# A change to a kernel

A Trainium2 kernel in raw Bass. Each change is traced through the code before it is run; then its result is given, and at the end why.

## The inputs

From the reference program:

~~~python
D_MODEL = 1024
BATCH = 1
SEQ = 512
DEPTH = 1
MEM_LEN = 256
D_MIX = D_MODEL
SSD_DIM = D_MIX // 2
SSD_HEAD_DIM = 64
SSD_HEADS = SSD_DIM // SSD_HEAD_DIM
SSD_GROUPS = 2
SSD_STATE = 64
CONV_K = 4
CHUNK = 128
SB_DIM = D_MIX - SSD_DIM
SB_HEAD_DIM = 64
SB_HEADS = SB_DIM // SB_HEAD_DIM
Q_BLOCK = 128
XA_HEADS = 4
XA_HEAD_DIM = 128
XA_DIM = XA_HEADS * XA_HEAD_DIM
D_FF = 4 * D_MODEL
EPS = 1e-5
GN = SSD_GROUPS * SSD_STATE
CONV_DIM = SSD_DIM + 2 * GN
IN_DIM = SSD_DIM + CONV_DIM + SSD_HEADS + 3 * SB_DIM
DEPTH_2 = 2
CHUNK_2 = 64
N_META = 16
N_MIXERS = 2
EPS_2 = 1e-6
GLA_HEADS = 4
GLA_KEY = D_MODEL // 2
GLA_DK = GLA_KEY // GLA_HEADS
GLA_DV = D_MODEL // GLA_HEADS
GLA_GATE_RANK = 16
GLA_TAU = 16.0
GLA_IN = 2 * GLA_KEY + 2 * D_MODEL
ATT_HEADS = 8
ATT_HEAD_DIM = D_MODEL // ATT_HEADS
KV_LATENT = 256
IDX_HEADS = 8
IDX_DIM = 64
TOPK_MAX = 256
DSA_IN = ATT_HEADS * ATT_HEAD_DIM + KV_LATENT + IDX_HEADS * IDX_DIM + IDX_DIM + IDX_HEADS
REL_BUCKETS = 32
def setup_inputs(seed=0):
    out = dict(first_inputs(seed))
    for name, value in second_inputs(seed + 1).items():
        if name != "x":
            out[name + "_2"] = value
    return out
def setup_inputs(seed=0):
    import zlib
    import numpy as np
    out = dict(_drawn_inputs(seed))
    spreads = {}
    factors = {'norm_xa_g': 8.0, 'norm_mem_g': 6.289, 'dsa_g_kv_2': 4.302}
    for name, (base, spread) in spreads.items():
        noise = np.random.default_rng([zlib.crc32(name.encode()), seed]).standard_normal(out[name].shape)
        drawn = base * np.exp(spread * noise) if base else spread * noise
        out[name] = __import__('jax').numpy.asarray(drawn.astype(out[name].dtype))
    for name, factor in factors.items():
        out[name] = (out[name] * factor).astype(out[name].dtype)
    return out
~~~

## The kernel

This version passes the check below. Parts that the changes do not touch are left out, as marked.

~~~python
from contextlib import ExitStack
import numpy as np
import concourse.bass as bass
from concourse import mybir
F32 = mybir.dt.float32
F32R = mybir.dt.float32r
ALU = mybir.AluOpType
ACT = mybir.ActivationFunctionType
AX = mybir.AxisListType
P = 128
D = 1024
KD = D // P
S1 = 512
META = 16
T2 = S1 + META
# ... lines 16 to 93 left out
def build(nc, weights, x_t, mem_t, meta_t, cols, consts, w_a2b, rel_t, rel_dram, w_sums, out):
# ... lines 95 to 97 left out
    with ctx:
# ... lines 99 to 103 left out
        def sem(name):
            if name not in sems:
                sems[name] = ctx.enter_context(nc.semaphore(name))
            return sems[name]
# ... lines 108 to 145 left out
        aux = pb("aux", [P, 4, 512])
# ... lines 147 to 200 left out
        p_t = sb("p_t", [P, 2, 4, S1], scope=after_v)
# ... lines 202 to 233 left out
        p_meta_t = sb("p_meta_t", [META, 2, S1], scope=c_parts)
# ... lines 235 to 239 left out
        seen_bias = sb("seen_bias", [P, 2, sum(META + P * n for n in range(1, 5))], scope=phase)
# ... lines 241 to 266 left out
        def h_tile(k, n):
            return wide(h, k, n) if n == T2 else one(h, k, META, T2)
# ... lines 269 to 417 left out
        def pe_linear(pe, L, hi, lo, first=0, ready=None, after=None, k_banks=1, between=None, first_unit=0,
                      deep=False):
            def unit(j, i):
# ... lines 421 to 425 left out
                if L.token_major:
                    width = UNIT // L.kc
                    starts = [0, META, META + P, META + 2 * P, META + 3 * P] if L.n == T2 else \
# ... lines 429 to 492 left out
        def act_evacuate(act, L, tile, after=None):
# ... lines 494 to 501 left out
        def act_splits(act, L, after=None):
# ... lines 503 to 516 left out
        def dve_evacuate(dve, L, tile, after=None):
# ... lines 518 to 594 left out
        def act_residual(act, L, N, after=None, splits_from=0):
# ... lines 596 to 661 left out
        def pool_final(pool):
# ... lines 663 to 672 left out
            for t in (KD - 2, KD - 1):
                nc.gpsimd.tensor_tensor(h[:, t, META:T2], h[:, t, META:T2], scale_d[:, 0:S1], ALU.mult)\
# ... lines 675 to 702 left out
        def dve_final(dve):
# ... lines 704 to 710 left out
            for t in range(0, KD - 2, 2):
                dve.wait_ge(sem("out_gained"), t + 2)
                nc.vector.tensor_tensor(h[:, t:t + 2, META:T2], h[:, t:t + 2, META:T2],
# ... lines 714 to 785 left out
        def dve_root(dve, N):
            n = N.n + N.first
            dve.wait_ge(sem("square_root"), N.roots0 + 1)
            if len(N.slots) == 2:
# ... lines 790 to 792 left out
                for metas in (scale_d[:, 0:META], scale_tok[:, 0, 0:1]):
# ... lines 794 to 819 left out
            def sem(self, what):
                return sem(f"norm_{what}")
# ... lines 822 to 886 left out
        def h1(k):
            return h[:, k, META:T2]
# ... lines 889 to 899 left out
        TOK = [(0, META)] + [(META + P * i, P) for i in range(4)]
        l_mix = LaterNorm(S1, EPS1, 0, tile_of(h, S1, META), gain_of("g_mix"), tile_of(x_hi, S1), tile_of(x_lo, S1),
# ... lines 902 to 909 left out
        l_xa = LaterNorm(S1, EPS1, 0, tile_of(h, S1, META), gain_of("g_xa"), *v_parts(S1))
        l_ff = LaterNorm(S1, EPS1, 0, tile_of(h, S1, META), gain_of("g_ff"), *v_parts(S1), quad=True)
        l_mix0 = LaterNorm(S1, EPS2, META, tile_of(h, S1, META), lambda k: g_fin_mix0[:, bass.ds(k, 1)],
                           *v_parts(S1, META), slots=(0, 1), square_scale=gain_of("g_fin"), tokens=TOK)
        l_ffn0 = LaterNorm(T2, EPS2, 0, tile_of(h, T2), gain_of("g_ffn0"), *v_parts(T2), quad=True)
        l_mix1 = LaterNorm(T2, EPS2, 0, tile_of(h, T2), gain_of("g_mix1"), *v_parts(T2), tokens=TOK)
        l_ffn1 = LaterNorm(S1, EPS2, 0, tile_of(h, S1, META), gain_of("g_ffn1"), *v_parts(S1), quad=True)
        l_fin = LaterNorm(S1, EPS2, 0, tile_of(h, S1, META), None, None, None)
# ... lines 918 to 1210 left out
        def pool_mixed_add(pool, t):
            pool.wait_ge(sem("fill_taken"), WA_FILL + t + 1)
            nc.gpsimd.tensor_tensor(h[:, t, META:T2], h[:, t, META:T2], tmp[:, 2 + t % 2, 0:S1], ALU.add)\
# ... lines 1214 to 1455 left out
        def cross_logits(hd, t, n=1):
# ... lines 1457 to 1576 left out
        def dve_cross(dve):
# ... lines 1578 to 1590 left out
            def normalized(hd):
                dve.wait_ge(sem("xa_exp"), hd + 1)
                link(dve, nc.vector.reciprocal(x_stat[:, hd, 0, :], x_stat[:, hd, 2, :]))
                nc.vector.tensor_tensor(xp[:, hd % 2, :, :], xp[:, hd % 2, :, :],
                                        spread(x_stat[:, hd, 0, :], [P, 4, MEM]), ALU.mult).then_inc(sem("xa_p"), 1)
# ... lines 1596 to 1605 left out
            normalized(0)
# ... lines 1607 to 1609 left out
            normalized(1)
            taken(3)
            normalized(2)
# ... lines 1613 to 1615 left out
            normalized(3)
# ... lines 1617 to 1714 left out
        def act_relu2(act, L, after=None):
# ... lines 1716 to 1760 left out
        def dve_relu2(dve, L, after=None):
# ... lines 1762 to 1834 left out
        GCHUNK = [(0, 0, META)] + [(1 + c // 2, 64 * (c % 2), 64) for c in range(8)]
# ... lines 1836 to 1885 left out
        def dve_gla_projections(dve):
            def first_block_out():
                link(dve, nc.vector.reciprocal(rstd[:, META:T2], rstd[:, META:T2]))
                for t in range(KD):
                    ins = nc.vector.scalar_tensor_tensor(h[:, t, META:T2], h[:, t, META:T2], param("g_fin", t),
                                                         rstd[:, META:T2], ALU.mult, ALU.mult)
# ... lines 1892 to 1940 left out
        GSPLIT = META + 2 * P
# ... lines 1942 to 2098 left out
        def act_swiglu(act, L, after=None):
# ... lines 2100 to 2135 left out
        def dve_swiglu(dve, L, after=None):
# ... lines 2137 to 2243 left out
        KEYS = [META + P * n for n in range(5)]
        BLOCK = [(0, META)] + [(META + P * i, P) for i in range(4)]
# ... lines 2246 to 2338 left out
        def pool_latent_lo(pool):
            for c in range(2):
                pool.wait_ge(sem("c_hi"), c + 1)
                nc.gpsimd.tensor_tensor(c_lo[:, c, :], c_t[:, c, :], c_hi[:, c, :].bitcast(F32), ALU.subtract)\
                    .then_inc(sem("c_lo"), 1)
        def act_keys_values(act):
            act_evacuate(act, DK, lambda j, i, m, s: nc.scalar.activation(
                half(k_all[:, m, :]), psum_tile(s, T2), ACT.Copy))
            nc.scalar.preload_act_table(ACT.Exp)
            act_evacuate(act, DV, lambda j, i, m, s: nc.scalar.activation(
                v_all[0:TOK[m][1], m, :].rearrange("p (x n) -> p x n", x=2), lin[s][0:TOK[m][1], :, :], ACT.Copy),
                after={(0, 4): lambda: [act_exp(act, 0, n) for n in (1, 2)]})
        HEADS = 8
        SEEN_AT = [0] + [sum(KEYS[1:n]) for n in TILES]
        def logits_in(n):
            return (None, lin[0][:, 0, 0:KEYS[1]], lin[0][:, 0, KEYS[1]:KEYS[1] + KEYS[2]],
                    lin[0][:, 1, 0:KEYS[3]], lin[1][:, :, 0:HALF])[n]
        def first_logits_in(n):
            return (None, aux[:, 0, 0:KEYS[1]], aux[:, 0, KEYS[1]:KEYS[1] + KEYS[2]],
                    aux[:, 1, 0:KEYS[3]])[n]
        def seen(hd, n):
            return seen_bias[:, hd % 2, SEEN_AT[n]:SEEN_AT[n] + KEYS[n]]
        def pool_bias_load(pool, hd):
            shifted = bass.AP(tensor=rel_dram.tensor, offset=hd * P * VEC + P - 1, ap=[[VEC - 1, P], [1, T2]])
            pool.dma_start(rel_bias[:, hd % 2, :], shifted).then_inc(sem(f"bias_loaded{hd % 2}"), 16)
        def pool_bias_first(pool):
            pool.wait_ge(sem("rel_kept"), 16)
            pool_bias_load(pool, 0)
            pool_bias_load(pool, 1)
        def seen_sum(eng, hd, n):
            at = REL0 - BLOCK[n][0]
            return eng.tensor_tensor(seen(hd, n), rel_bias[:, hd % 2, at:at + KEYS[n]], scores_of(n), ALU.add)
        def pool_attend(pool):
            pool.wait_ge(sem("at_logits_read"), 3)
            for hd in range(1, HEADS):
                pool.wait_ge(sem(f"bias_loaded{hd % 2}"), 16 * (hd // 2 + 1))
                for n in TILES:
                    if hd == 1:
                        pool.wait_ge(sem("masks_ready"), n)
                    else:
                        pool.wait_ge(sem("at_logits_read"), 4 * (hd - 1) + n - 2)
                    seen_sum(nc.gpsimd, hd, n).then_inc(sem("seen_ready"), 1)
                if hd == 1:
                    pool.wait_ge(sem("at_logits_read"), 4)
                    pool_bias_load(pool, 2)
                if hd + 2 < HEADS:
                    pool.wait_ge(sem("seen_ready"), 4 * hd)
                    pool_bias_load(pool, hd + 2)
        def pe_first_logits(pe):
            slot, before, _ = AQ.tile(0, 0, 0)
            pe.wait_ge(sem(f"lin_taken{slot}"), before + 1)
            slot, before, _ = DK.tile(0, 0, 0)
            pe.wait_ge(sem(f"lin_taken{slot}"), before + 1)
            for n in (1, 2, 3):
                mm = nc.tensor.matmul(first_logits_in(n), aq_t[:, 0, queries(n)], k_all[:, 0, 0:KEYS[n]],
                                      start=True, stop=True)
                if n > 1:
                    mm.then_inc(sem("at_logits"), 2 if n == 2 else 1)
        def pe_attend(pe):
            def logits(hd, tiles):
                if hd:
                    pe.wait_ge(sem("at_logits_read"), 4 * (hd - 1) + tiles[-1])
                for n in tiles:
                    for x, (a, b) in enumerate(((0, HALF), (HALF, T2)) if n == 4 else ((0, KEYS[n]),)):
                        o = logits_in(n)[:, x, :] if n == 4 else logits_in(n)
                        mm = nc.tensor.matmul(o, aq_t[:, hd, queries(n)], k_all[:, hd, a:b], start=True, stop=True)
                mm.then_inc(sem("at_logits"), len(tiles))
            def turned(hd, n):
                m = 4 * hd + n - 1
                pe.wait_ge(sem("at_p"), m + 1)
                if m >= 2:
                    pe.wait_ge(sem("at_pt"), m - 1)
                if hd and n == 1:
                    pe.wait_ge(sem("at_meta_pt"), hd)
                for b in range(n + 1):
                    k0, kn = BLOCK[b]
                    o = aux[0:kn, 3, queries(n)] if b == 0 else aux[:, 1 + n % 2, queries(b)]
                    mm = nc.tensor.transpose(o, tmp[:, n - 1, k0:k0 + kn], const("ident"))
                mm.then_inc(sem("at_turned"), 1)
            def mix(hd, blocks):
                d = slice(hd * P, hd * P + P)
                if blocks[0] == 0:
                    pe.wait_ge(sem("at_meta_pt"), hd + 1)
                    if hd:
                        pe.wait_ge(sem("at_lo"), hd)
                for b in blocks:
                    if b == 0:
                        nc.tensor.matmul(aux[:, 0, :], v_all[0:META, 0, d], p_meta_t[:, hd % 2, :],
                                         start=True, stop=False)
                        continue
                    q0 = (b - 1) * P
                    mm = nc.tensor.matmul(aux[:, 0, q0:S1], v_all[:, b, d], p_t[:, hd % 2, b - 1, q0:S1],
                                          start=False, stop=(b == 4))
                if blocks[-1] == 4:
                    mm.then_inc(sem("at_o"), 1)
            pe.wait_ge(sem("lin_taken1"), DV.tiles_end // 2)
            logits(0, (4,))
            for hd in range(HEADS):
                more = hd + 1 < HEADS
                turned(hd, 1)
                if hd == 0:
                    wait_taken(pe, DV)
                if more:
                    logits(hd + 1, (1, 2))
                if hd == 0:
                    pe.wait_ge(sem("at_logits_read"), 3)
                turned(hd, 2)
                if hd:
                    mix(hd - 1, (0, 1))
                turned(hd, 3)
                if more:
                    logits(hd + 1, (3,))
                if hd:
                    mix(hd - 1, (2, 3, 4))
                turned(hd, 4)
                if more:
                    logits(hd + 1, (4,))
            mix(HEADS - 1, (0, 1, 2, 3, 4))
        def act_exp(act, hd, n):
            act.wait_ge(sem("at_max"), 4 * hd + n)
            t, st = tmp[:, n - 1, 0:KEYS[n]], at_stat[:, n - 1, :]
            nc.scalar.activation(t, t, ACT.Exp, bias=st[:, 1:2], accum_out=st[:, 2:3])\
                .then_inc(sem("at_exp"), 1)
        def act_attend(act):
            def exp(hd, n):
                act_exp(act, hd, n)
            def turned(hd, n):
# ... lines 2466 to 2478 stand in the diff
            exp(0, 3)
            exp(0, 4)
            for hd in range(HEADS):
                more = hd + 1 < HEADS
                turned(hd, 1)
                turned(hd, 2)
                if more:
                    exp(hd + 1, 1)
                turned(hd, 3)
                if more:
                    exp(hd + 1, 2)
                if hd:
                    output(hd - 1)
                turned(hd, 4)
                if more:
                    exp(hd + 1, 3)
                    exp(hd + 1, 4)
            output(HEADS - 1)
        def dve_attend(dve):
            def biased(hd, n):
                m = 4 * hd + n - 1
                t, st = tmp[:, n - 1, 0:KEYS[n]], at_stat[:, n - 1, :]
                dve.wait_ge(sem("at_logits"), m + 1)
                if hd:
                    dve.wait_ge(sem("seen_ready"), m - 3)
                    dve.wait_ge(sem("at_turned"), m - 3)
                nc.vector.scalar_tensor_tensor(as_bank(t, n), (logits_in if hd or n == 4 else first_logits_in)(n),
                                               scale_tok[:, 2, n:n + 1],
                                               as_bank(seen(hd, n), n), ALU.mult, ALU.add)\
                    .then_inc(sem("at_logits_read"), 1)
                dve.wait_ge(sem("at_logits_read"), m + 1)
                nc.vector.tensor_reduce(st[:, 1:2], t, AX.X, ALU.max, negate=True).then_inc(sem("at_max"), 1)
            def normalized(hd, n):
                m = 4 * hd + n - 1
                t, st = tmp[:, n - 1, 0:KEYS[n]], at_stat[:, n - 1, :]
                dve.wait_ge(sem("at_exp"), m + 1)
                link(dve, nc.vector.reciprocal(st[:, 3:4], st[:, 2:3]))
                nc.vector.tensor_scalar(t, t, st[:, 3:4], None, ALU.mult).then_inc(sem("at_p"), 1)
            def output_lo(hd):
                dve.wait_ge(sem("at_hi"), hd + 1)
                nc.vector.tensor_tensor(x_lo[:, hd, 0:S1], aux[:, 0, :], x_hi[:, hd, 0:S1].bitcast(F32), ALU.subtract)\
                    .then_inc(sem("at_lo"), 1)
            dve.wait_ge(sem("bias_loaded0"), 16)
            for n in TILES:
                if n == 4:
                    normalized(0, 1)
                    normalized(0, 2)
                dve_mask(dve, n)
                dve.wait_ge(sem("masks_ready"), n)
                link(dve, seen_sum(nc.vector, 0, n))
# ... lines 2529 to 2536 stand in the diff
                if more:
                    biased(hd + 1, 2)
                normalized(hd, 4)
# ... lines 2540 to 2545 stand in the diff
                    biased(hd + 1, 4)
            output_lo(HEADS - 1)
        def act_dsa_projections(act):
            next_hi(act, KW, 0, 0)
            act_root(act, l_mix1)
            slot, before, n = KW.tile(0, 0, 0)
            act.wait_ge(sem("lin_done"), n + 1)
            nc.scalar.activation(half(wi_row[:, :]), lin[slot][64:72, :, 0:HALF], ACT.Copy, scale=W_IDX_SCALE)\
                .then_inc(sem("wi_row"), 1)
            act.wait_ge(sem(f"lin_taken{slot}"), before + 1)
            nc.scalar.activation(ki_hi[:, :], ki_t[:, :], ACT.Copy).then_inc(sem("ki_hi"), 1)
            for u in range(2):
                next_hi(act, QI, u, 0)
                for m in range(2):
                    t = 2 * u + m
                    slot, _, n = QI.tile(u, m, 0)
                    act.wait_ge(sem("lin_done"), n + 1)
                    nc.scalar.activation(qi_parts[0:64, 2 * t, :], lin[slot][0:64, 0, :], ACT.Copy)
                    nc.scalar.activation(qi_parts[64:128, 2 * t + 1, :], lin[slot][64:128, 0, :], ACT.Copy)\
                        .then_inc(sem("qi_hi"), 1)
        def dve_dsa_projections(dve):
            next_lo(dve, KW, 0, 0)
            dve_root(dve, l_mix1)
            slot, _, n = KW.tile(0, 0, 0)
            dve.wait_ge(sem("lin_done"), n + 1)
            dve.wait_ge(sem("wi_row"), 1)
            for r in (0, 64):
                ins = nc.vector.tensor_tensor(half(ki_t[r:r + 64, :]), lin[slot][0:64, :, 0:HALF],
                                              half(scale_d[0:64, :]), ALU.mult)
            ins.then_inc(sem(f"lin_taken{slot}"), 1)
            dve.wait_ge(sem("ki_hi"), 1)
            nc.vector.tensor_tensor(ki_lo[:, :], ki_t[:, :], ki_hi[:, :].bitcast(F32), ALU.subtract)\
                .then_inc(sem("ki_lo"), 1)
            def qi_lo(j, i, m, slot):
                t = 2 * (2 * i + j) + m
                dve.wait_ge(sem("qi_hi"), t + 1)
                nc.vector.tensor_tensor(qi_parts[64:128, 2 * t, :], lin[slot][0:64, 0, :],
                                        qi_parts[0:64, 2 * t, :].bitcast(F32), ALU.subtract)
                return nc.vector.tensor_tensor(qi_parts[0:64, 2 * t + 1, :], lin[slot][64:128, 0, :],
                                               qi_parts[64:128, 2 * t + 1, :].bitcast(F32), ALU.subtract)
            dve_evacuate(dve, QI, qi_lo)
        def dve_latent(dve, m):
            slot, _, n = C_.tile(0, m, 0)
            dve.wait_ge(sem("lin_done"), n + 1)
            nc.vector.tensor_tensor(half(c_t[:, m, :]), psum_tile(slot, T2), half(scale_d[:, :]), ALU.mult)\
                .then_inc(sem(f"lin_taken{slot}"), 1)
        def pool_stick(pool):
            def clear(N, sums_before):
                pool.wait_ge(sem("square_sums"), sums_before)
                nc.gpsimd.memset(squares[:, N.slots[0], :], 0.0).then_inc(sem("square_added"), 2)
            def add_square(N, t):
                pool.wait_ge(sem("square_added"), N.added0 + t)
                pool.wait_ge(sem("square"), N.squares0 + t + 1)
                acc = squares[:, N.slots[0], 0:N.n]
                nc.gpsimd.tensor_tensor(acc, acc, tmp[:, t % 2, 0:N.n], ALU.add).then_inc(sem("square_added"), 1)
            pool.wait_ge(sem("qk_scaled"), 4)
            pool.dma_start(rel_dram[:, 0:1, :], rel_vec.unsqueeze(1)).then_inc(sem("rel_row"), 16)
            pool.wait_ge(sem("square_added"), l_mem.added0 + l_mem.k)
            pool_sb_other(pool, 0)
            pool.wait_ge(sem("rel_row"), 16)
            pool.dma_start(rel_dram[:, 1:P, :], rel_dram[:, 0:1, :].broadcast_to([8, P - 1, VEC]))\
                .then_inc(sem("rel_kept"), 16)
            pool_sb_other(pool, 1)
            clear(l_ssd, l_mix.idx + 1)
            pool.wait_ge(sem("square_added"), l_ssd.added0)
            pool_sb_other(pool, 2)
            add_square(l_ssd, 0)
            add_square(l_ssd, 1)
            pool.wait_ge(sem("square_added"), l_ssd.added0 + 2)
            pool_sb_other(pool, 3)
            add_square(l_ssd, 2)
            add_square(l_ssd, 3)
            clear(l_sb, l_mem.idx + 1)
            pool.wait_ge(sem("square_added"), l_sb.added0)
            pool_sb_other(pool, 4)
            pool_sb_other(pool, 5)
            pool_sb_other(pool, 6)
            pool_mixed_add(pool, 0)
            add_square(l_sb, 0)
            pool_mixed_add(pool, 1)
# ... lines 2626 to 2642 left out
        def meta_tile(slot):
            return tmp[:, slot, 0:KD * META].rearrange("p (k t) -> p k t", k=KD)
        block = ctx.enter_context(nc.Block())
        @block.sync
        def _(sp):
            sp.dma_start(w_raw[:, 0, :], weights[0]).then_inc(sem("w_loaded0"), 16)
            for t in range(0, KD, 2):
                sp.dma_start(h[:, t:t + 2, META:T2], x_t[:, t:t + 2, :]).then_inc(sem(f"x_loaded{t}"), 16)
            sp.dma_start(cst[:, :, :], consts).then_inc(sem("consts_loaded"), 16)
            sp.dma_start(w_raw[:, 1, :], weights[1]).then_inc(sem("w_loaded1"), 16)
            sp.dma_start(h[:, :, 0:META], meta_t).then_inc(sem("meta_loaded"), 16)
            for unit in range(2, n_units):
                sp_unit(sp, unit)
            for t in range(0, KD, 2):
# ... lines 2657 to 2660 left out
                sp.dma_start(out[:, t:t + 2, :], h[:, t:t + 2, META:T2]).then_inc(sem("out_written"), 16)
            sp.wait_ge(sem("out_written"), 16 * KD // 2)
        @block.scalar
        def _(act):
# ... lines 2665 to 2683 left out
            nc.scalar.activation(v_hi[:, :, 0:META], meta_tile(2), ACT.Copy).then_inc(sem("meta_hi"), 1)
# ... lines 2685 to 2743 left out
        def _(dve):
# ... lines 2745 to 2770 left out
            metas = h[:, :, 0:META]
            nc.vector.tensor_tensor(meta_tile(2), metas, spread(gain_row("g_mix0"), [P, KD, META]), ALU.mult)\
# ... lines 2773 to 2775 left out
            nc.vector.tensor_reduce(squares[:, 1, 0:META], meta_tile(3).rearrange("p k t -> p t k"), AX.X, ALU.add)
            dve.wait_ge(sem("meta_hi"), 1)
            link(dve, nc.vector.tensor_tensor(v_lo[:, :, 0:META], meta_tile(2), v_hi[:, :, 0:META].bitcast(F32),
# ... lines 2779 to 2797 left out
        def _(pe):
# ... lines 2799 to 2814 left out
            pe_linear(pe, QI, v_hi, v_lo, first=META)
            pe_index_weights(pe)
            pe_linear(pe, C_, v_hi, v_lo, between=pe_index(pe))
            pe_linear(pe, AQ, v_hi, v_lo, first=META,
# ... lines 2819 to 2929 left out
~~~

## The check

Each version is built for the chip and then run in the instruction-level simulator with its race detector on. The run must end, and the outputs must be finite and agree with the reference within bounds. A version can fail by a data race, a semaphore race, a deadlock, NaN or inf, wrong values, a read of memory that it has not written, or a refusal by the build. The simulator fills memory that was never written with NaN and refuses most reads of bytes that still belong to an earlier tile. The race detector takes semaphore waits and drains, with what follows from them, as order. Queue order serves between TensorE's matmuls and transposes, except in the row-tile case below; on another engine it does not order a compute instruction's write after an earlier compute instruction's read, whatever the distance. It also counts as data races, when nothing orders them, two engines on one PSUM bank and 32-partition quadrant, reads included; two matmuls from different row tiles of one tiling mode into one bank and quadrant; and two Pool instructions in which different Q7 cores both read or both write the same 16 partitions, the cores being counted from each operand's start partition. A wait on an engine's compute instruction covers its earlier compute instructions. Most reads of SBUF or PSUM bytes last written under another tensor's name are refused, padding included.

## Change 1, to the kernel above

~~~diff
--- before.py
+++ after.py
@@ -2466,13 +2466,12 @@
                 act.wait_ge(sem("at_turned"), 4 * hd + n)
                 if hd >= 2 and n == 1:
                     act.wait_ge(sem("at_o"), hd - 1)
+                if n == 4:
+                    nc.scalar.activation(p_meta_t[:, hd % 2, :], aux[0:META, 3, :], ACT.Copy)\
+                        .then_inc(sem("at_meta_pt"), 1)
                 nc.scalar.activation(p_t[:, hd % 2, 0:n, queries(n)],
                                      aux[:, 1 + n % 2, 0:n * P].rearrange("p (b q) -> p b q", b=n), ACT.Copy)\
                     .then_inc(sem("at_pt"), 1)
-                if n == 4:
-                    act.wait_ge(sem("at_pt"), 4 * hd + 4)
-                    nc.scalar.activation(p_meta_t[:, hd % 2, :], aux[0:META, 3, :], ACT.Copy)\
-                        .then_inc(sem("at_meta_pt"), 1)
             def output(hd):
                 act.wait_ge(sem("at_o"), hd + 1)
                 nc.scalar.activation(x_hi[:, hd, 0:S1], aux[:, 0, :], ACT.Copy).then_inc(sem("at_hi"), 1)
@@ -2529,8 +2528,6 @@
                 biased(0, n)
             for hd in range(HEADS):
                 more = hd + 1 < HEADS
-                if hd:
-                    normalized(hd, 2)
                 if more:
                     biased(hd + 1, 1)
                 normalized(hd, 3)
@@ -2540,6 +2537,7 @@
                 if more:
                     biased(hd + 1, 3)
                     normalized(hd + 1, 1)
+                    normalized(hd + 1, 2)
                 if hd:
                     output_lo(hd - 1)
                 if more:
~~~

### Trace

1. Hunk 1, `turned(hd, n)` on ScalarE: for `n == 4` the copy `aux[0:META, 3, :]` to `p_meta_t[:, hd % 2, :]`, with its `at_meta_pt` increment, moves ahead of the `p_t` copy. `act.wait_ge(sem("at_pt"), 4 * hd + 4)` is removed. Hunk 2, DVE loop: `normalized(hd, 2)` leaves the head of each trip with `hd > 0`. Hunk 3: `normalized(hd + 1, 2)` is added after `normalized(hd + 1, 1)`. It touches `tmp[:, 1]`, `at_stat[:, 1]`, `at_exp` and `at_p`.

2. Hunks 2 and 3, order of `at_p`. Old order: (hd,3), (hd,4), (hd+1,1), then (hd+1,2) at the next trip. The new order is the same sequence. The prologue already issues `normalized(0, 1)` and `normalized(0, 2)`, and trip 0 never had the removed call. Trip 7 adds nothing because `more` is false. The count keeps its meaning.

3. Does the earlier `normalized(hd + 1, 2)` wait on something behind it? Trip 0: it needs `at_exp` >= 6. ScalarE reaches `exp(1, 2)` after `turned(0, 3)`, which needs `at_turned` 3. PE's `turned(0, 3)` needs `at_p` 3 from `normalized(0, 3)`, earlier on DVE, and `at_pt` 1. `exp(1, 2)` needs `at_max` 6 from `biased(1, 2)`, also earlier. Trip 3: `at_exp` >= 18 needs `turned(3, 3)`, hence `at_p` 15 from `normalized(3, 3)`, which is earlier. On PE before it, `mix(2, (0, 1))` needs `at_meta_pt` 3 and `at_lo` 2, both from earlier trips. Trip 6: `at_exp` >= 30 comes the same way. No cycle.

4. Bytes of `tmp[:, 1]`: the exp result is covered by the `at_exp` wait, and the previous head's transpose reads are closed before `biased(hd + 1, 2)` by `at_turned` >= 4·hd+2. The reciprocal still goes through `link`. Operands are unchanged in kind.

5. Hunk 1, PSUM side. The meta copy reads bank 3 after `at_turned` >= 4·hd+4, so all four transposes have landed. PE overwrites bank 3 only after `if hd and n == 1: pe.wait_ge(sem("at_meta_pt"), hd)`. The write to `p_meta_t[:, hd % 2]` follows the n == 1 wait `at_o` >= hd-1, which covers the mix of head hd-2. This part holds.

6. What did the removed wait give others? Previously `at_meta_pt` = hd+1 implied `at_pt` >= 4·hd+4, so all four `p_t` copies had landed. Now the increment sits on an instruction before the n == 4 `p_t` copy, and implies only `at_pt` >= 4·hd+3. The consumer is `mix`, which has `pe.wait_ge(sem("at_meta_pt"), hd + 1)` and `pe.wait_ge(sem("at_lo"), hd)`, but no `at_pt` wait.

7. Heads 0 to 6: `mix(hd - 1, (0, 1))` stands after `turned(hd, 2)`, with m = 4·hd+1 and `pe.wait_ge(sem("at_pt"), m - 1)`, thus `at_pt` >= 4·hd. For hd = 1 that is 4, exactly head 0's last copy; for hd = 4 it is 16, head 3's last; for hd = 7 it is 28, head 6's last. These mixes stay ordered by that other wait.

8. Head 7: `mix(HEADS - 1, (0, 1, 2, 3, 4))` follows `turned(7, 4)`, where m = 31 and the wait is `at_pt` >= 30. Then `at_meta_pt` >= 8 covers copies through `at_pt` 31, and `at_lo` >= 7 is `output_lo(6)`, resting on `output(6)`, which ScalarE issues before `turned(7, 4)`. None reaches `at_pt` 32. The n == 4 copy writes `p_t[:, 1, 0:4, queries(4)]`, the last 128 query columns (384 to 511). The matmul for b = 1 reads `p_t[:, 1, 0, 0:512]`, and b = 2, 3, 4 read up to S1 too, all including those columns. A ScalarE write and a TensorE read of the same SBUF bytes have nothing between them. The engines have independent streams ordered only through semaphores, as the Trainium skill's architecture overview states.

9. PSUM during that overlap: the copy reads aux bank 1 (1 + 4 % 2), and mix writes bank 0. No bank conflict there; the fault is on SBUF `p_t`. Stale contents would be head 5's finite values, so NaN is not the leading result.

10. Weighing: the DVE move is sound in counts and progress. Hunk 1 leaves the final head's mix unordered with the last `p_t` copy, on every schedule as far as semaphores go. Forecast: the race detector reports a data race on `p_t`; wrong values would only be its possible consequence.

Verdict before the run: it fails with a data race (chance of passing: 3 in 100).

### Result

The version failed with a data race.

~~~text
RaceCondition: Single-core race (core 0)
READ(p_t) without proper synchronization with prior op WRITE(p_t) which is Activation instruction #873, but this READ is only synchronized with Activation instructions through #872.
Prior Instruction I-2567 : ACT Activation out=[dt.float32@p_t_set+2432:[[4096, 128], [512, 4], [1, 128]]] in=[dt.float32@aux_set+512:[[2048, 128], [1, 512]], 0, 1, 0] func=ActivationFunctionType.Copy  update:S[at_pt]++1
Current Instruction I-17652 :  PE Matmult out=[dt.float32@aux_set:[[2048, 128], [1, 512]]] in=[dt.float32@p_t_set+2048:[[4096, 128], [1, 512]], dt.float32@v_all_set+1920:[[5120, 128], [1, 128]]] start_tensor_calc=False stop_tensor_calc=False tile_size=(128, 128) tile_position=(0, 0) 
~~~

## Trying a fix

Step 8 found it: Activation #873 writes p_t at offset 2432 (2048 + 384), head 7's n == 4 copy. The b = 1 matmul reads 512 columns from 2048, ordered only through #872, the moved meta copy. `mix` must itself wait for `at_pt` 4 * hd + 4.

~~~diff
--- before.py
+++ after.py
@@ -2420,4 +2420,5 @@
                 if blocks[0] == 0:
                     pe.wait_ge(sem("at_meta_pt"), hd + 1)
+                    pe.wait_ge(sem("at_pt"), 4 * hd + 4)
                     if hd:
                         pe.wait_ge(sem("at_lo"), hd)
~~~

For head 7 the new wait is `at_pt` >= 32, the last increment, so every `p_t` copy precedes the mix. ScalarE reaches that copy after `at_turned` 32, which PE signals before the mix, so no cycle arises. For heads 0 to 6 the count equals the one that `turned(hd + 1, 2)` already awaited. The moved DVE call keeps its order and counts. The remaining risk is a fault in left-out lines that the first one hid. Chance of passing: 94 in 100.

The patched version passed the check.

The pass confirms that, in the simulator, the wait for `at_pt` 32 orders the last copy before the last mix, and that no second fault was hidden; the patched version was not run on a chip. The patch cures the fault and keeps both moves. For heads 0 to 6 the new wait repeats a count already awaited, so no overlap is given up. No run tested the DVE move alone.

## Why change 1 failed

The rule comes from the Trainium skill's architecture overview: engines synchronize only through semaphores, and unsynced access to the same memory is a real hazard. Before the change, the meta copy stood after the n == 4 `p_t` copy and behind `act.wait_ge(sem("at_pt"), 4 * hd + 4)`, so `at_meta_pt` vouched for that copy too. For the check the place alone would have been enough, since a wait on an engine's compute instruction covers its earlier compute instructions; the fault is the increment moved ahead of the copy. With the change, nothing orders head 7's mix after that copy, so a chip can multiply head 5's stale columns. How often it would is not run.

The trace in hindsight. Step 8 decided it, and step 7 explains why heads 0 to 6 escape. The pass of the patched version, which keeps the moved `normalized(hd + 1, 2)` and the meta copy placed first, settles for the simulator the progress question of step 3 and the bank 3 question of step 5. Step 9's expectation of finite stale values stays not run.

To carry over. When a semaphore increment is moved ahead of another instruction on its engine, list every consumer that relied on it for that instruction, and check the last loop trip separately, since waits of a following trip cannot cover it there.
